# A change to a kernel

A Trainium2 kernel in raw Bass. Each change is traced through the code before it is run; then its result is given, and at the end why.

## The inputs

From the reference program:

~~~python
D_MODEL = 1024
BATCH = 1
SEQ = 512
DEPTH = 1
CHUNK = 64
Q_BLOCK = 128
N_MEM = 256
HEAD_DIM = 64
A_HEADS = 4
A_QK_DIM = HEAD_DIM
A_V_DIM = 2 * HEAD_DIM
B_HEADS = 8
B_DIM = HEAD_DIM
B_LEFT_CHUNKS = 8
B_BAND = B_LEFT_CHUNKS + 1
REL_CLIP = 128
C_HEADS = 4
C_DIM = 128
D_FF = 2816
ROPE_THETA = 10000.0
EPS = 1e-6
NEG = -1e30
N_BRANCH = 3
A_Q = A_HEADS * 2 * A_QK_DIM
A_V = A_HEADS * A_V_DIM
B_W = B_HEADS * B_DIM
C_W = C_HEADS * C_DIM
BRANCH_W = 512
IN_COLS = 2 * A_Q + A_V + 3 * B_W + C_W
_first_inputs = first_inputs
_narrow_inputs = first_inputs
MEM_LEN = 256
NSA_HEADS = 16
NSA_KV_GROUPS = 4
NSA_HPG = NSA_HEADS // NSA_KV_GROUPS
CMP_LEN = 32
CMP_STRIDE = 16
CMP_HIDDEN = 256
SEL_BLOCK = 64
SEL_TOPK = 8
WINDOW = 512
ROPE_THETA_2 = 500000.0
ROPE_DIM = HEAD_DIM // 4
RNN_WIDTH = D_MODEL
RNN_BLOCKS = 16
RNN_BLOCK_DIM = RNN_WIDTH // RNN_BLOCKS
CONV_WIDTH = 4
RGLRU_C = 8.0
XATTN_HEADS = 4
XATTN_WIDTH = XATTN_HEADS * HEAD_DIM
D_FF_2 = 4 * D_MODEL
def setup_inputs(seed=0):
    out = dict(first_inputs(seed))
    for name, value in second_inputs(seed + 1).items():
        if name != "x":
            out[name + "_2"] = value
    return out
def setup_inputs(seed=0):
    import zlib
    import numpy as np
    out = dict(_drawn_inputs(seed))
    spreads = {}
    factors = {'mem_2': 8.0,
     'g_mix_2': 8.0,
     'w_in_2': 8.0,
     'cmp_pos_k_2': 8.0,
     'cmp_pos_v_2': 64.0,
     'w_cmp_k1_2': 8.0,
     'w_cmp_k2_2': 8.0,
     'w_cmp_v1_2': 8.0,
     'w_cmp_v2_2': 8.0,
     'conv_w_2': 64.0,
     'conv_b_2': 64.0,
     'w_rg_a_2': 64.0,
     'b_rg_a_2': 64.0,
     'w_rg_i_2': 64.0,
     'b_rg_i_2': 64.0,
     'rg_lambda_2': 64.0,
     'g_mem_2': 8.0,
     'w_mem_kv_2': 8.0,
     'w_xo_2': 8.0,
     'w_o_2': 8.0,
     'g_mlp_2': 64.0,
     'g_final_2': 8.062,
     'w_up_2': 6.456,
     'w_down_2': 5.896}
    for name, (base, spread) in spreads.items():
        noise = np.random.default_rng([zlib.crc32(name.encode()), seed]).standard_normal(out[name].shape)
        drawn = base * np.exp(spread * noise) if base else spread * noise
        out[name] = __import__('jax').numpy.asarray(drawn.astype(out[name].dtype))
    for name, factor in factors.items():
        out[name] = (out[name] * factor).astype(out[name].dtype)
    return out
~~~

## The kernel

This version passes the check below. Parts that the changes do not touch are left out, as marked.

~~~python
import math
from contextlib import ExitStack
import numpy as np
import concourse.bass as bass
from concourse import mybir
F32 = mybir.dt.float32
F32R = mybir.dt.float32r
ACT = mybir.ActivationFunctionType
ALU = mybir.AluOpType
AX = mybir.AxisListType
P = 128
T = 512
# ... lines 13 to 22 left out
NCMP = 31
NC32 = 32
HD = 64
LAMBDA_INIT = 0.8 - 0.6 * math.exp(-0.3 * 0)
VEC_COLS = {}
# ... lines 28 to 40 left out
for _name, _n in (
    ("ident", 128), ("mask_chunk", 512), ("mask_causal", 512), ("mask_cmp", 128), ("valid", 4),
# ... lines 43 to 48 left out
def shape_constants():
    f = np.float32
    out = np.zeros((P, NCST), f)
    def put(name, a):
        at, n = CST_COLS[name]
        out[: a.shape[0], at:at + n] = a.reshape(a.shape[0], n)
    put("ident", np.eye(P, dtype=f))
    p, c = np.arange(P)[:, None], np.arange(P)[None, :]
    chunk, causal = np.zeros((P, T), f), np.zeros((P, T), f)
    chunk[:, T - P:] = np.where(c // CHUNK > p // CHUNK, NEG, 0)
    causal[:, T - P:] = np.where(c > p, NEG, 0)
    put("mask_chunk", chunk)
    put("mask_causal", causal)
    tok = np.arange(T).reshape(TT, P)
    n = np.arange(NC32)
    ok = (16 * n[None, None, :] + 31 <= tok.T[:, :, None]) & (n < NCMP)[None, None, :]
    put("mask_cmp", np.where(ok, 0, NEG).astype(f))
    put("valid", (tok.T >= 31).astype(f))
    put("pads", (T - 1 - tok.T).astype(f))
    put("pad_cap", np.where(tok.T < T - 1, 0, 3e38).astype(f))
    inv = f(10000.0) ** (-np.arange(32, dtype=f) / f(32))
    ang = tok.T[:, :, None].astype(f) * inv
    cos, sin = np.cos(ang).astype(f), np.sin(ang).astype(f)
    put("cosA", np.concatenate([cos, cos], -1))
    put("sinA", np.concatenate([-sin, sin], -1))
    inv2 = f(1.0) / (f(500000.0) ** (np.arange(0, 16, 2, dtype=f) / f(16)))
    ang = tok.T[:, :, None].astype(f) * inv2
    put("cosN", np.cos(ang).astype(f))
    put("sinN", np.sin(ang).astype(f))
    ang = (np.arange(NCMP) * 16 + 31)[:, None].astype(f) * inv2
    put("cosC", np.cos(ang).astype(f))
    put("sinC", np.sin(ang).astype(f))
    return out
def build(nc, a, out, stop=None):
    ctx = ExitStack()
    with ctx:
        sem = lambda name: ctx.enter_context(nc.semaphore(name))
        top = [16512]
        peak = [0]
        def place(name, shape, dt=F32, at=None):
            size = 4
            for n in shape[1:]:
                size *= n
            off = top[0] if at is None else at
            t = nc.alloc_sbuf_tensor_at(name, shape, dt, offset=off)
            if at is None:
                top[0] += (size + 31) // 32 * 32
                peak[0] = max(peak[0], top[0])
                assert top[0] <= 229344, (name, top[0])
            return t
        xT_at = top[0]
        xT = place("xT", [P, DC, T])
        hH = place("hH", [P, DC, T], F32R)
        hL = place("hL", [P, DC, T], F32R)
        wraw = [place(f"wraw{s}", [P, 2048]) for s in range(2)]
        whi = [place(f"whi{s}", [P, 2048], F32R) for s in range(2)]
        wlo = [place(f"wlo{s}", [P, 2048], F32R) for s in range(2)]
        cst = place("cst", [P, NCST])
        vec = place("vec", [P, NVEC])
        ones = place("ones", [P, P])
        mk_at = top[0]
        mkT = place("mkT", [P, 4, MEM])
        mv = place("mv", [P, MT, 512])
        m2kT = place("m2kT", [P, 2, MEM])
        m2v = place("m2v", [P, MT, 256])
        st = place("st", [P, 96])
        nst = place("nst", [P, 3, TT, 8])
        eps = place("eps", [P, 1])
        gs = place("gs", [P, 8])
        lamw = place("lamw", [P, 8])
        kcT = place("kcT", [P, 2, NC32])
        vcp = place("vcp", [P, 4, HD])
        norm_at = top[0]
        sqb = [place(f"sqb{s}", [P, T]) for s in range(2)]
        acc = place("acc", [P, T])
        htmp = [place(f"htmp{s}", [P, T]) for s in range(2)]
        diag = place("diag", [P, TT, P])
# ... lines 126 to 131 stand in the diff
        of_sq = place("of_sq", [P, T], at=S_at + 8192)
        def C(name):
            at, n = CST_COLS[name]
            return cst[:, at:at + n]
        def V(name, c=0, n=1):
            at, _ = VEC_COLS[name]
            return vec[:, at + c:at + c + n]
        ident = C("ident")
        memx = [place(f"memx{m}", [P, MT, D]) for m in range(2)]
        mH = [place(f"mH{m}", [P, DC, MEM], F32R) for m in range(2)]
        mL = [place(f"mL{m}", [P, DC, MEM], F32R) for m in range(2)]
        tkM = place("tkM", [P, MT, 512])
        xin = place("xin", [P, TT, D], at=top[0])
        assert top[0] + 16384 <= 229344
        top[0] = arena
        gH = place("gH", [P, 16, T], F32R)
        gL = place("gL", [P, 16, T], F32R)
        act_t = [place(f"act_t{s}", [P, T]) for s in range(2)]
        prod = [place(f"prod{s}", [P, T]) for s in range(2)]
        prod_junk = place("junk", [P, D], at=norm_at + 4096 + 2048)
        top[0] = arena
        oT = place("oT", [P, 12, T])
        QZ = [place(f"QZ{s}", [P, T]) for s in range(4)]
        bias2 = [bias, place("bias1", [P, T])]
        PT_at = top[0]
        PT = [place(f"PT{s}", [P, TT, T]) for s in range(2)]
        tk = place("tk", [P, TT, T], at=PT_at)
        rtab = place("rtab", [P, 4, TT, HD], at=PT_at + 8192)
        QT = place("QT", [P, 4, T])
        KT = place("KT", [P, 4, T])
        Vt = place("Vt", [P, TT, 512])
        rt = [place(f"rt{s}", [P, T], at=norm_at + 4096 + 2048 * s) for s in range(2)]
        top[0] = arena + 24576
        oH = [place(f"oH{s}", [P, 4, T], F32R) for s in range(2)]
        oL = [place(f"oL{s}", [P, 4, T], F32R) for s in range(2)]
        y = place("y", [P, DC, T])
        sg = [place(f"sg{s}", [P, T], at=norm_at + 2048 * s) for s in range(2)]
        gt = [place(f"gt{s}", [P, T], at=norm_at + 4096 + 2048 * s) for s in range(2)]
        top[0] = arena
        kcv = place("kcv", [P, 4, T])
        Z = [place(f"Z{s}", [P, 4, T]) for s in range(2)]
        w1c = [place(f"w1c{s}", [P, 16, 256]) for s in range(2)]
        RB = place("RB", [P, 16, 4, NCMP])
        hid = place("hid", [P, 2, 4 * NCMP])
        w2c = place("w2c", [P, 2, 2, HD])
        kct = place("kct", [NCMP, 4, HD])
        crn = place("crn", [NCMP, 4, 4, 8])
        top[0] = arena
        xc = place("xc", [P, DC, T])
        rg = place("rg", [P, DC, T])
        gi = place("gi", [P, DC, T])
        av = place("av", [P, DC, T])
        wrg = [place(f"wrg{s}", [P, DC, P]) for s in range(2)]
        xp = [place(f"xp{s}", [P, T + 4], at=norm_at + 2080 * s) for s in range(2)]
        rt2 = [place(f"rt2{s}", [P, T], at=norm_at + 4160 + 2048 * s) for s in range(2)]
        sp8 = place("sp8", [P, 8, 8], at=norm_at + 8256)
        gg = place("gg", [P, DC, T], at=xT_at)
        sgm = [place(f"sgm{s}", [P, T], at=norm_at + 2080 * s) for s in range(2)]
        yacc = xc
        top[0] = arena + 16384
        QZ2 = [place(f"QZn{s}", [P, T]) for s in range(4)]
        PT2_at = top[0]
        PT2 = [place(f"PTn{s}", [P, TT, T]) for s in range(2)]
        tk2 = place("tk2", [P, TT, T], at=PT2_at)
        rn = [place(f"rn{s}", [P, 8, 8], at=PT2_at + 8192 + 256 * s) for s in range(4)]
        kT2 = place("kT2", [P, 4, T])
        yn = place("yn", [P, DC, T])
        PTc = place("PTc", [P, T])
# ... lines 200 to 206 stand in the diff
        oxH = place("oxH", [P, 2, T], F32R)
        oxL = place("oxL", [P, 2, T], F32R)
        yx = place("yx", [P, DC, T])
        assert top[0] <= arena + 16384 + 8192 + 16384 + 8192
        ps = [ctx.enter_context(nc.psum_tensor(f"ps{b}", [P, T], F32)) for b in range(8)]
        cst_in, x_in, mem_in = sem("cst_in"), sem("x_in"), sem("mem_in")
        w_raw = [sem(f"w_raw{s}") for s in range(2)]
        w_hi = [sem(f"w_hi{s}") for s in range(2)]
        w_lo = [sem(f"w_lo{s}") for s in range(2)]
        slot0_used = sem("slot0_used")
        mm_full = [sem(f"mm_full{b}") for b in range(8)]
        mm_free = [sem(f"mm_free{b}") for b in range(8)]
        pool_cst = sem("pool_cst")
        dve_step, act_step = sem("dve_step"), sem("act_step")
        sq_ready, sq_used = sem("sq_ready"), sem("sq_used")
        stat_full, sd_ready, diag_ready, rr_full = sem("stat_full"), sem("sd_ready"), sem("diag_ready"), sem("rr_full")
        h_tmp, h_hi, h_lo = sem("h_tmp"), sem("h_hi"), sem("h_lo")
        g_hi, g_lo, g_prod = sem("g_hi"), sem("g_lo"), sem("g_prod")
        tok_sq, tok_red, tok_sd, tok_ready = sem("tok_sq"), sem("tok_red"), sem("tok_sd"), sem("tok_ready")
        turn_full, turn_free = sem("turn_full"), sem("turn_free")
        def rows(w):
            return w.rearrange("(c p) n -> p c n", p=P)
        def cols_of(w, base, step, n=256):
            return lambda i: rows(w)[:, :, bass.ds(i * step + base, n)]
        stages = {}
        count = {"k": 0, "b": [0] * 8, "s0": 0}
        def stage(name, its, src, shp, banks, rel):
            stages[name] = dict(its=its, src=src, shp=shp, k0=count["k"], m0=list(count["b"]), rel=rel,
                                s0=count["s0"], name=name)
            count["k"] += its
            for b in banks:
                count["b"][b] += its
            if rel[0] is None:
                count["s0"] += its
        def tok_stage(name, its, w, c0, step=512):
            src = [lambda i, h=h: rows(w)[:, 4 * h:4 * h + 4, bass.ds(i * step + c0, 512)] for h in range(2)]
            n_banks = MT if name in ("mk", "mv", "m2") else TT
            stage(name, its, src, [(4, 512)] * 2, range(n_banks), [None, n_banks - 1])
        def quad_stage(name, its, w, c0, step=512, off=256):
            stage(name, its, [cols_of(w, c0, step), cols_of(w, c0 + off, step)], [(8, 256)] * 2, range(4), [1, 3])
        def down_stage(name, its, w, r0, nk):
            src = [lambda i, s=s: rows(w)[:, r0:r0 + nk, bass.ds(i * 256 + 128 * s, 128)] for s in range(2)]
            stage(name, its, src, [(nk, 128)] * 2, (0, 2), [0, 2])
        def ffn_stages(n, wg, wu, wd):
            for half, (c0, its, nk) in enumerate(((0, 6, 12), (1536, 5, 10))):
                stage(f"up{n}{half}", its, [cols_of(wg, c0, 256), cols_of(wu, c0, 256)], [(8, 256)] * 2, range(4), [1, 3])
                down_stage(f"dn{n}{half}", 4, wd, 12 * half, nk)
        W2 = a["w_in_2"][0]
        tok_stage("mk", 1, a["w_mem_kv"][0], 0)
        tok_stage("mv", 1, a["w_mem_kv"][0], 512)
        tok_stage("m2", 1, a["w_mem_kv_2"][0], 0)
        ffn_stages(1, a["ffn1_wg"][0], a["ffn1_wu"][0], a["ffn1_wd"][0])
        for n, name in enumerate(("aq", "ak", "av", "bq", "bk", "bv", "cq")):
            tok_stage(name, 1, a["w_in"][0], 512 * n)
        for n in range(3):
            wb = a["w_branch"][0, n]
            stage(f"gate{n}", 4, [cols_of(a["w_gate"][0], 1024 * n, 256), cols_of(wb, 0, 256)],
                  [(8, 256), (4, 256)], range(4), [1, 3])
        quad_stage("wo", 2, a["w_out"][0], 0)
        ffn_stages(2, a["ffn2_wg"][0], a["ffn2_wu"][0], a["ffn2_wd"][0])
        quad_stage("kc", 1, W2, 1024)
        quad_stage("gr", 2, W2, 3632)
        quad_stage("xr", 2, W2, 2608)
        quad_stage("m1", 2, W2, 4912 + 1024)
        tok_stage("q", 2, W2, 0)
        tok_stage("ksv", 1, W2, 1536)
        tok_stage("kwv", 1, W2, 2048)
        stage("qx", 1, [cols_of(W2, 4656, 0), cols_of(W2, 2560, 0, 48)], [(8, 256), (8, 48)], (0, 1, 2), [1, 2])
        quad_stage("m0", 2, W2, 4912)
        stage("xo", 1, [cols_of(a["w_xo_2"][0], 0, 0, 512), cols_of(a["w_xo_2"][0], 512, 0, 512)], [(2, 512)] * 2, range(8), [3, 7])
        quad_stage("m2g", 2, W2, 4912 + 2048)
        quad_stage("wo2", 2, a["w_o_2"][0], 0)
        for half in range(2):
            quad_stage(f"mu{half}", 4, a["w_up_2"][0], 2048 * half)
            down_stage(f"md{half}", 4, a["w_down_2"][0], 16 * half, 16)
        LAST = "md1"
        def loop(eng, n, body):
# ... lines 284 to 298 left out
        G0, at = {}, 0
# ... lines 300 to 308 left out
        red0, at = {}, 0
# ... lines 310 to 335 left out
        s_full, s_taken, s_masked, s_exp, s_norm = (sem(x) for x in ("s_full", "s_taken", "s_masked", "s_exp", "s_norm"))
# ... lines 337 to 414 left out
                    pool.dma_start(Z[m][0:64, g, :], src).then_inc(z_in[m], 16)
                    pool.dma_start(Z[m][64:128, g, 0:T - 1], src[:, 1:T]).then_inc(z_in[m], 16)
            pool.wait_ge(vc_done, 1)
            for m in range(2):
                pool.memset(wrg[m][:, :, :], 0.0).then_inc(wrg_zero, 1)
            pool.wait_ge(wrg_zero, 2)
            for m, n in enumerate("ai"):
                w = a[f"w_rg_{n}_2"][0].rearrange("(c b) i j -> b i c j", b=2)
                for b in range(2):
                    pool.dma_start(wrg[m][64 * b:64 * b + 64, :, 64 * b:64 * b + 64], w[b]).then_inc(rg_in, 16)
            if stop in ("xr", "gr", "m1", "q"): return
            pool.wait_ge(y1_done, DC)
            for z in range(4):
                half = slice(64, 128) if z < 2 else slice(0, 64)
                pool.wait_ge(qz_zero, 4 + z)
                pool.memset(QZ2[z][half, :], 0.0).then_inc(qz_zero, 1)
            pool.wait_ge(qz_zero, 8)
            pool.memset(PTc[:, :], 0.0).then_inc(qz_zero, 1)
            if stop in ("m0", "xo", "m2g"): return
            pool.wait_ge(pv_done, PV_RING + attn_at["X"]["M0"])
            pool.wait_ge(spilled, 16)
            pool.dma_start(xT[:, :, :].rearrange("p c t -> p (c t)"), spill).then_inc(spill_back, 16)
            if stop == "wo2": return
            pool_squares(pool, NORM["g_mlp"])
            pool_squares(pool, NORM["g_final"])
        class Order:
            def __init__(self, eng, sem_):
                self.eng, self.sem, self.n, self.i, self.per = eng, sem_, 0, None, 0
            def __call__(self, ins):
                ins.then_inc(self.sem, 1)
                self.n += 1
                self.eng.wait_ge(self.sem, self.n if self.i is None else self.i * self.per + self.n)
            def loop(self, n, per, body):
                if n < 3:
                    for i in range(n):
                        at = self.n
                        body(i)
                        assert self.n == at + per, (self.n - at, per)
                else:
                    at = self.n
                    with self.eng.Fori(0, n) as i:
                        self.i, self.per = i, per
                        body(i)
                        assert self.n == at + per, (self.n - at, per)
                    self.i, self.n = None, at + n * per
        def full(S, b, i):
            return i + (S["m0"][b] + 1)
        def free_before(S, b, i):
            return i + (S["m0"][b] + 1)
        def free_after(S, b, i):
            return i + (S["m0"][b] + 2)
        def act_split(act, S, s, i):
            if S["name"] == LAST and isinstance(i, int) and i == S["its"] - 1:
                return
            act.wait_ge(w_raw[s], i * 16 + 16 * (S["k0"] + 2))
            if S["rel"][s] is None:
                act.wait_ge(slot0_used, i + (S["s0"] + 1))
            else:
                act.wait_ge(mm_full[S["rel"][s]], full(S, S["rel"][s], i))
            act.activation(whi[s][:, :], wraw[s][:, :], ACT.Copy).then_inc(w_hi[s], 1)
        def dve_split(dve, S, s, i):
            if S["name"] == LAST and isinstance(i, int) and i == S["its"] - 1:
                return
            dve.wait_ge(w_hi[s], i + (S["k0"] + 2))
            dve.tensor_tensor(wlo[s][:, :], wraw[s][:, :], f32(whi[s][:, :]), ALU.subtract).then_inc(w_lo[s], 1)
        def last_peeled(S, eng_loop):
            if S["name"] == LAST:
                def run(body):
                    eng_loop(S["its"] - 1, body)
                    body(S["its"] - 1)
                return run
            return lambda body: eng_loop(S["its"], body)
        def step_of(kind, t):
            if kind == "A":
                return t // 8, t % 2, (t % 8) // 2
            if kind == "N":
# ... lines 491 to 496 stand in the diff
            return MEM if kind in ("C", "X") else P * (qt + 1)
        def turned(kind, t):
            return kind != "A" or t % 2 == 1
        def turn_no(kind, t):
            return t // 2 if kind == "A" else t
        def last_of_map(kind, t):
            if kind == "A":
                return t // 8 if t % 8 == 7 else None
            if kind == "N":
                h, r = t // 9, t % 9
                return {0: 3 * h, 4: 3 * h + 1, 8: 3 * h + 2}.get(r)
            return t // 4 if t % 4 == 3 else None
        def pt_of(kind, m, pt):
            if kind == "N":
                return (PTc, pt[0], pt[1])[m % 3]
            return pt[m % 2]
        def group_of(kind, m):
            return m if kind in ("A", "C") else m // 6 if kind == "N" else 0
        def S_(A, i, t):
            return i * A["n"] + (A["S0"] + t)
        def T_(A, i, u):
            return i * A["turns"] + (A["T0"] + u)
        def M_(A, i, m):
            return i * A["maps"] + (A["M0"] + m)
        def O_(A, i, g):
            return i * A["groups"] + (A["O0"] + g)
        def pe_attention(pe, name, q_of, k_of, v_of):
# ... lines 524 to 533 stand in the diff
                        bank = ps[4 + t % 4]
                        pe.wait_ge(s_masked, S_(A, i, t) + (1 - S_RING)) if not (isinstance(i, int) and S_(A, i, t) < S_RING) else None
                        if m == "c":
                            for q in range(TT):
                                mm = pe.matmul(bank[:, q * NC32:(q + 1) * NC32], q_of(i, h, m, q), k_of(i, h, m, NC32), start=True, stop=True)
                        else:
# ... lines 540 to 546 stand in the diff
                        bank = ps[u % 2]
                        pe.wait_ge(s_norm, S_(A, i, t) + 1)
# ... lines 549 to 558 stand in the diff
                        if m is None:
                            continue
                        g = group_of(kind, m)
                        u = turn_no(kind, te)
                        pe.wait_ge(t_free, T_(A, i, u) + (T_RING + 1))
                        if A["groups"] == 1:
                            if m == 0:
                                pe.wait_ge(o_free, O_(A, i, g) + O_RING)
                        elif kind != "N" or m % 6 == 0:
                            pe.wait_ge(o_free, O_(A, i, g) + 1)
                        obank = ps[2 + g % 2]
                        src = pt_of(kind, m, pt)
                        mm = v_of(i, m, src, obank)
                        mm.then_inc(pv_done, 1)
                    if kind == "A" and t >= 0 and t in (11, 15):
                        h = 0 if t == 11 else 1
                        pe.wait_ge(oa_ready, i * 2 + (h + 1))
                        for q in range(TT):
                            mm = pe.transpose(ps[2 + h][:, q * P:(q + 1) * P], of32[:, q * P:(q + 1) * P], ident)
                        mm.then_inc(oa_done, 1)
            loop(pe, A["its"], body)
        def act_attention(act, name, o_to):
# ... lines 581 to 586 stand in the diff
                act.activation(of_sq[:, :], ps[2 + h][:, :], ACT.Square).then_inc(oa_sq, 1)
                act.activation(of32[:, :], ps[2 + h][:, :], ACT.Copy).then_inc(oa_sq, 1)
                act.wait_ge(oa_red, i * 2 + (h + 1))
                act.activation(st[:, 24:28], st[:, 20:24], ACT.Sqrt, bias=eps[:, 0:1], scale=1.0 / P).then_inc(oa_sd, 1)
            def head_store(i, h):
# ... lines 592 to 612 stand in the diff
                        bank = ps[u % 2]
                        te = next(x for x in range(t, A["n"]) if last_of_map(kind, x) is not None)
                        mp = last_of_map(kind, te)
                        dst = pt_of(kind, mp, pt)
                        act.wait_ge(t_full, T_(A, i, u) + 1)
                        act.wait_ge(pv_done, M_(A, i, mp) + (PV_RING - 2 if kind == "N" else PV_RING - 1))
                        if m == "c":
                            act.activation(dst[0:NC32, :], bank[0:NC32, :], ACT.Copy).then_inc(t_free, 1)
                        else:
                            nk = width(kind, m, qt) // P
                            act.activation(dst[:, 0:nk, qt * P:(qt + 1) * P], bank[:, 0:nk * P].rearrange("p (c q) -> p c q", c=nk),
                                           ACT.Copy).then_inc(t_free, 1)
                    if kind == "A":
                        if t in (9, 15):
                            head_output(i, 0 if t == 9 else 1)
                        if t in (11, 15):
                            head_store(i, 0 if t == 11 else 1)
                    elif t >= 0:
                        for te in ((t - 4, t - 3, t - 2, t - 1, t) if t == A["n"] - 1 else (t - 4,)):
                            mp = last_of_map(kind, te) if te >= 0 else None
                            if mp is None:
                                continue
                            g = group_of(kind, mp)
                            if kind == "C" or (kind == "N" and mp % 6 == 5) or (kind in "BX" and mp == 1):
                                act.wait_ge(pv_done, M_(A, i, mp) + (PV_RING + 1))
                                act.activation(o_to(i, g), ps[2 + g % 2][:, :], ACT.Copy).then_inc(o_free, 1)
            loop(act, A["its"], body)
        def dve_attention(dve, order, name, stage_in, mask_of, gate_of=None):
            kind = name[0]
            A = attn_at[name]
            def body(i):
                stage_in(i)
                for slot in range(A["n"] + 1):
                    if slot < A["n"]:
# ... lines 647 to 653 stand in the diff
                            v = s_[:, 0:n].rearrange("p (q k) -> p q k", q=TT)
                            order(dve.tensor_reduce(st[:, 32:36], v, AX.X, ALU.max))
                            dve.tensor_tensor(v, v, st[:, 32:36].unsqueeze(2).broadcast_to([P, TT, NC32]), ALU.subtract).then_inc(s_masked, 1)
                        else:
                            if kind == "B" and qt == 0:
                                dve.wait_ge(bias_ready, i * 2 + (t // 4 + 1))
                            dve.sem_inc(s_taken, 1)
                            neg_max = st[:, 8 + t % 4:9 + t % 4]
                            scored = dve.tensor_tensor_reduce(s_[:, 0:n], ps[4 + t % 4][:, 0:n], mask_of(t, n), -1.0,
                                                              0.0 if m == "w" and qt < TT - 1 else 3e38, ALU.add, ALU.min, neg_max)
                            if m == "w" and qt == TT - 1:
                                order(scored)
                                order(dve.tensor_scalar(st[:, 52 + t % 4:53 + t % 4], neg_max, 0.0, None, ALU.min))
                                scored = dve.tensor_tensor(neg_max, neg_max, C("pad_cap")[:, qt:qt + 1], ALU.min)
                            scored.then_inc(s_masked, 1)
                    t = slot - 1
# ... lines 670 to 676 stand in the diff
                            v = s_[:, 0:n].rearrange("p (q k) -> p q k", q=TT)
                            order(dve.tensor_reduce(st[:, 36:40], v, AX.X, ALU.add))
                            order(dve.reciprocal(st[:, 40:44], st[:, 36:40]))
                            order(dve.tensor_tensor(st[:, 44:48], st[:, 40:44], gate_of(i, h, m, None), ALU.mult))
                            dve.tensor_tensor(v, v, st[:, 44:48].unsqueeze(2).broadcast_to([P, TT, NC32]), ALU.mult).then_inc(s_norm, 1)
                        else:
                            if m == "w":
                                order(dve.scalar_tensor_tensor(st[:, 12 + c:13 + c], st[:, 48 + c:49 + c], C("pads")[:, qt:qt + 1],
                                                               st[:, 12 + c:13 + c], ALU.mult, ALU.add))
# ... lines 686 to 692 stand in the diff
                                                  ALU.mult, ALU.mult).then_inc(s_norm, 1)
                            else:
                                dve.tensor_scalar(s_[:, 0:n], s_[:, 0:n], st[:, 16 + c:17 + c], None, ALU.mult).then_inc(s_norm, 1)
                                if kind == "A":
                                    dve.wait_ge(s_norm, S_(A, i, t) + 1)
                    if kind == "A" and t in (10, 15):
                        h = 0 if t == 10 else 1
                        dve.wait_ge(oa_sq, i * 4 + (2 * h + 2))
                        dve.tensor_reduce(st[:, 20:24], of_sq[:, :].rearrange("p (q d) -> p q d", q=TT), AX.X, ALU.add).then_inc(oa_red, 1)
                        dve.wait_ge(oa_sd, i * 2 + (h + 1))
                        order(dve.reciprocal(st[:, 28:32], st[:, 24:28]))
                        v = of32[:, :].rearrange("p (q d) -> p q d", q=TT)
                        dve.tensor_tensor(v, v, st[:, 28:32].unsqueeze(2).broadcast_to([P, TT, P]), ALU.mult).then_inc(oa_ready, 1)
            order.loop(A["its"], A["order"], body)
        def attention_over(eng, name):
            A = attn_at[name]
            eng.wait_ge(t_free, T_RING + A["T0"] + A["its"] * A["turns"])
            eng.wait_ge(o_free, O_RING + A["O0"] + A["its"] * A["groups"])
        def mm3(pe, o, lh, ll, rh, rl, start, stop):
            pe.matmul(o, lh, rh, start=start, stop=False)
            pe.matmul(o, lh, rl, start=False, stop=False)
            return pe.matmul(o, ll, rh, start=False, stop=stop)
        def pe_cols(pe, S, banks, rh, rl, ready, n=T, width_=P):
            def body(i):
                for s in range(2):
                    nk, nc_ = S["shp"][s]
                    pe.wait_ge(w_lo[s], i + (S["k0"] + 1))
                    for g, b in enumerate(banks[s]):
                        pe.wait_ge(mm_free[b], free_before(S, b, i))
                        for kc in range(nk):
                            at = kc * nc_ + g * P
                            if g == 0:
                                ready(pe, s, kc)
                            mm = mm3(pe, ps[b][:, 0:n], whi[s][:, at:at + P], wlo[s][:, at:at + P],
                                     rh(i, s, kc), rl(i, s, kc), kc == 0, kc == nk - 1)
                        mm.then_inc(mm_full[b], 1)
            loop(pe, S["its"], body)
        def pe_toks(pe, S, i, lh, ll, ready, tiles=TT):
            for s in range(2):
                pe.wait_ge(w_lo[s], i + (S["k0"] + 1))
                for t in range(tiles):
                    if s == 0:
                        pe.wait_ge(mm_free[t], free_before(S, t, i))
                    for k in range(4):
                        kc = 4 * s + k
                        if t == 0:
                            ready(pe, s, kc)
                        a_, b_ = lh[:, kc, t * P:(t + 1) * P], ll[:, kc, t * P:(t + 1) * P]
                        wh, wl = whi[s][:, k * 512:(k + 1) * 512], wlo[s][:, k * 512:(k + 1) * 512]
                        mm = mm3(pe, ps[t][:, :], a_, b_, wh, wl, kc == 0, kc == 7)
                    if s == 1:
                        mm.then_inc(mm_full[t], 1)
                if s == 0:
                    mm.then_inc(slot0_used, 1)
        def pe_norm(pe, name):
            j = NORM[name]
            pe.wait_ge(sq_used, 2 + 8 * (j + 1))
            for q in range(TT):
                mm = pe.matmul(ps[4][:, q:q + 1], acc[:, q * P:(q + 1) * P], ones[:, 0:1], start=True, stop=True)
            mm.then_inc(stat_full, 1)
            pe.wait_ge(diag_ready, j + 1)
            pe.matmul(ps[5][:, :], ones[:, :], diag[:, :, :].rearrange("p a b -> p (a b)"), start=True, stop=True).then_inc(rr_full, 1)
        def pe_turn(pe, name, cols, nchunks, tiles=TT, src=None):
            t0, c0 = PREP[name]
            if name == "m2":
                pe.wait_ge(mm_free[1], free_after(stages["m2"], 1, 0))
            else:
                pe.wait_ge(tok_ready, t0 + tiles)
            for c in range(nchunks):
                if c0 + c >= 4:
                    pe.wait_ge(turn_free, c0 + c - 3)
                for t in range(tiles):
                    mm = pe.transpose(ps[4 + (c0 + c) % 4][:, t * P:(t + 1) * P], cols(t, c), ident)
                mm.then_inc(turn_full, 1)
        def hset_ready(name):
            j = HSET[name]
            def ready(pe, s, kc):
# ... lines 770 to 822 left out
        def pe_compress(pe):
# ... lines 824 to 839 left out
            for aa in range(2):
                mm = pe.transpose(ps[6][:, 256 + aa * NC32:256 + aa * NC32 + NCMP],
                                  kct[:, 2 * aa:2 * aa + 2, :].rearrange("p g d -> p (g d)"), ident[0:NCMP, 0:NCMP])
# ... lines 843 to 852 left out
        def _(pe):
            pe.wait_ge(cst_in, 32)
            pe.wait_ge(x_in, 32)
            for c in range(DC):
                if c >= 2:
                    pe.wait_ge(xt_ready, c - 1)
                for t in range(TT):
                    mm = pe.transpose(ps[6 + c % 2][:, t * P:(t + 1) * P], xin[:, t, c * P:(c + 1) * P], ident)
                mm.then_inc(x_turned, 1)
            for m in range(2):
                pe.wait_ge(mem_norm_ready, m + 1)
                for c in range(0, DC, 2):
# ... lines 865 to 867 left out
                    for d in range(2):
                        for t in range(MT):
                            mm = pe.transpose(ps[n % 4][:, (2 * d + t) * P:(2 * d + t + 1) * P],
                                              memx[m][:, t, (c + d) * P:(c + d + 1) * P], ident)
# ... lines 872 to 985 left out
            for c in range(DC):
# ... lines 987 to 989 left out
                for t in range(TT):
                    mm = pe.transpose(ps[6 + c % 2][:, t * P:(t + 1) * P], htmp[c % 2][:, t * P:(t + 1) * P], ident)
                mm.then_inc(out_turned, 1)
        def act_norm_scale(act, name):
            j = NORM[name]
            act.wait_ge(stat_full, j + 1)
            act.activation(st[:, 0:4], ps[4][:, 0:4], ACT.Sqrt, bias=eps[:, 0:1], scale=1.0 / D).then_inc(sd_ready, 1)
# ... lines 997 to 1035 left out
        def act_quad(act, name, evac, after=None):
# ... lines 1037 to 1046 left out
        def act_tok_norm(act, name, tiles, heads, tkb):
# ... lines 1048 to 1058 left out
            for t in range(tiles):
                act.wait_ge(tok_red, r0 + t + 1)
                act.activation(nst[:, 1, t, 0:heads], nst[:, 0, t, 0:heads],
                               ACT.Sqrt, bias=eps[:, 0:1], scale=heads / 512.0).then_inc(tok_sd, 1)
# ... lines 1063 to 1074 left out
        def _(act):
# ... lines 1076 to 1079 left out
            for m in range(2):
                for t in range(MT):
                    order(act.activation(prod_junk[:, 0:D], memx[m][:, t, :], ACT.Square, accum_out=st[:, 64 + 2 * m + t:65 + 2 * m + t]))
                act.activation(st[:, 68 + 2 * m:70 + 2 * m], st[:, 64 + 2 * m:66 + 2 * m], ACT.Sqrt, bias=eps[:, 0:1], scale=1.0 / D).then_inc(mem_sd, 1)
# ... lines 1084 to 1115 left out
            act.activation(lamw[:, 2:4], lamw[:, 0:2], ACT.Exp).then_inc(lam_exp, 1)
# ... lines 1117 to 1150 left out
            for n in range(3):
                S = stages[f"gate{n}"]
                def body(i, S=S, n=n):
                    for g in range(2):
                        act.wait_ge(mm_full[g], full(S, g, i))
                        act.wait_ge(mm_free[2 + g], free_before(S, 2 + g, i))
                        act.activation(sg[g][:, :], ps[g][:, :], ACT.Sigmoid,
                                       bias=vec[:, bass.ds(i * 2 + (VEC_COLS["b_gate"][0] + 8 * n + g), 1)]).then_inc(mm_free[g], 1)
# ... lines 1159 to 1199 left out
            act.activation(kcT[:, :, 0:NCMP], ps[6][:, 256:256 + 2 * NC32].rearrange("p (a n) -> p a n", a=2)[:, :, 0:NCMP], ACT.Copy)
# ... lines 1201 to 1211 left out
            act.activation(sp8[:, 1, :], sp8[:, 0, :], ACT.Exp, scale=-1.0).then_inc(sp_exp, 1)
            for c in range(DC):
                for m, (t, n) in enumerate(((rg, "b_rg_a"), (gi, "b_rg_i"))):
                    act.wait_ge(rg_full, 2 * c + m + 1)
                    act.activation(t[:, c, :], ps[4 + 2 * (c % 2) + m][:, :], ACT.Sigmoid, bias=V(n, c)).then_inc(rg_sig, 1)
            act.wait_ge(sp_ready, 1)
            act.wait_ge(rg_sig, 16)
            for c in range(DC):
                act.activation(av[:, c, :], rg[:, c, :], ACT.Exp, scale=sp8[:, 6, c:c + 1]).then_inc(rg_a, 1)
# ... lines 1221 to 1303 left out
        def dve_norm_scale(dve, order, name):
            j = NORM[name]
            dve.wait_ge(sd_ready, j + 1)
            order(dve.reciprocal(st[:, 4:8], st[:, 0:4]))
            dve.tensor_tensor(diag[:, :, :], ident.unsqueeze(1).broadcast_to([P, TT, P]),
                              st[:, 4:8].unsqueeze(2).broadcast_to([P, TT, P]), ALU.mult).then_inc(diag_ready, 1)
# ... lines 1310 to 1360 left out
        def dve_tok_norm(dve, order, name, tiles, heads, tkb, rope=None):
# ... lines 1362 to 1369 left out
            for t in range(tiles):
# ... lines 1371 to 1377 left out
                else:
                    order(dve.tensor_tensor(v, v, r, ALU.mult))
                    c_ = rtab[:, rope, t, :].unsqueeze(1).broadcast_to([P, heads, HD])
                    s_ = rtab[:, rope + 1, t, :].unsqueeze(1).broadcast_to([P, heads, HD])
# ... lines 1382 to 1384 left out
                    dve.tensor_tensor(t2[:, :, 0:32], v[:, :, 32:64], s_[:, :, 0:32], ALU.mult)
                    order(dve.tensor_tensor(t2[:, :, 32:64], v[:, :, 0:32], s_[:, :, 32:64], ALU.mult))
                    dve.tensor_tensor(v, t1, t2, ALU.add).then_inc(tok_ready, 1)
        def dve_tok_rope(dve, order, name, stage_name, i):
            S = stages[stage_name]
            for t in range(TT):
# ... lines 1391 to 1394 left out
                s_ = C("sinN")[:, 8 * t:8 * t + 8].unsqueeze(1).broadcast_to([P, 8, 8])
                for n, (x_, f_) in enumerate(((x1, c_), (x2, s_), (x2, c_), (x1, s_))):
# ... lines 1397 to 1404 left out
        def _(dve):
            order = Order(dve, dve_step)
            for b in range(8):
                dve.memset(st[:, 80 + b:81 + b], 0.0).then_inc(mm_free[b], 1)
            dve.memset(st[:, 88:89], 0.0).then_inc(t_free, T_RING)
            dve.memset(st[:, 89:90], 0.0).then_inc(pv_done, PV_RING)
            dve.memset(st[:, 90:91], 0.0).then_inc(o_free, O_RING)
            dve.memset(st[:, 91:92], 0.0).then_inc(g_prod, 2)
# ... lines 1413 to 1420 left out
            for m in range(2):
                dve.wait_ge(mem_sd, m + 1)
                order(dve.reciprocal(st[:, 72 + 2 * m:74 + 2 * m], st[:, 68 + 2 * m:70 + 2 * m]))
                for t in range(MT):
                    ins = dve.tensor_scalar(memx[m][:, t, :], memx[m][:, t, :], st[:, 72 + 2 * m + t:73 + 2 * m + t], None, ALU.mult)
# ... lines 1426 to 1566 left out
            s_ = C("sinC")[0:NCMP, :].unsqueeze(1).broadcast_to([NCMP, 4, 8])
            r_ = [crn[:, n, :, :] for n in range(4)]
            for n, (x_, f_) in enumerate(((x1, c_), (x2, s_), (x2, c_), (x1, s_))):
# ... lines 1570 to 1710 left out
        at, n = VEC_COLS[name]
# ... lines 1712 to 1729 left out
    at = np.clip(np.arange(P)[:, None] + T - P - np.arange(T)[None, :], -P, P) + P
# ... lines 1731 to 1744 left out
~~~

## The check

Each version is built for the chip and then run in the instruction-level simulator with its race detector on. The run must end, and the outputs must be finite and agree with the reference within bounds. A version can fail by a data race, a semaphore race, a deadlock, NaN or inf, wrong values, a read of memory that it has not written, or a refusal by the build. The simulator fills memory that was never written with NaN and refuses most reads of bytes that still belong to an earlier tile.

## Change 1, to the kernel above

~~~diff
--- before.py
+++ after.py
@@ -126,6 +126,7 @@
         arena = top[0]
         S_at = norm_at
         Sm = [place(f"Sm{s}", [P, T], at=S_at + 2048 * s) for s in range(4)]
+        Sm.append(place("Sm4", [P, T], at=S_at + 8192))
         bias = place("bias", [P, T], at=S_at + 8192)
         vst = place("vst", [P, TT, P], at=S_at + 10240)
         of32 = place("of32", [P, T], at=S_at + 10240)
@@ -200,7 +201,6 @@
         ng = place("ng", [P, TT, 48])
         qx = place("qx", [P, 2, T])
         ox = place("ox", [P, 2, T])
-        assert top[0] <= 229344
         q2 = place("q2", [P, DC, T], at=xT_at)
         v2 = place("v2", [P, TT, 512], at=mk_at)
         top[0] = arena + 16384
@@ -491,6 +491,10 @@
                 h, r = t // 9, t % 9
                 return (h, "c", 0) if r == 0 else (h, "s" if r < 5 else "w", (r - 1) % 4)
             return t // 4, 0, t % 4
+        def lag_of(kind):
+            return 4 if kind in "NX" else 3
+        def S_of(kind, t):
+            return Sm[t % (lag_of(kind) + 1)]
         def width(kind, m, qt):
             if m == "c":
                 return 4 * NC32
@@ -524,10 +528,11 @@
             kind = name[0]
             A = attn_at[name]
             pt = PT2 if kind in "NX" else PT
+            lag = lag_of(kind)
             stage0 = A["stage0"]
             def body(i):
                 pe.wait_ge(staged, i + (stage0 + 1))
-                for slot in range(A["n"] + 3):
+                for slot in range(A["n"] + lag):
                     if slot < A["n"]:
                         t = slot
                         h, m, qt = step_of(kind, t)
@@ -540,7 +545,7 @@
                             n = width(kind, m, qt)
                             mm = pe.matmul(bank[:, 0:n], q_of(i, h, m, qt), k_of(i, h, m, n), start=True, stop=True)
                         mm.then_inc(s_full, 1)
-                    t = slot - 3
+                    t = slot - lag
                     if t >= 0 and turned(kind, t):
                         h, m, qt = step_of(kind, t)
                         u = turn_no(kind, t)
@@ -549,10 +554,10 @@
                         pe.wait_ge(t_free, T_(A, i, u) + 1)
                         if m == "c":
                             for q in range(TT):
-                                mm = pe.transpose(bank[0:NC32, q * P:(q + 1) * P], Sm[t % 4][:, q * NC32:(q + 1) * NC32], ident)
+                                mm = pe.transpose(bank[0:NC32, q * P:(q + 1) * P], S_of(kind, t)[:, q * NC32:(q + 1) * NC32], ident)
                         else:
                             for kc in range(width(kind, m, qt) // P):
-                                mm = pe.transpose(bank[:, kc * P:(kc + 1) * P], Sm[t % 4][:, kc * P:(kc + 1) * P], ident)
+                                mm = pe.transpose(bank[:, kc * P:(kc + 1) * P], S_of(kind, t)[:, kc * P:(kc + 1) * P], ident)
                         mm.then_inc(t_full, 1)
                     for te in ((t - 2, t - 1, t) if t == A["n"] - 1 else (t - 2,)):
                         m = last_of_map(kind, te) if te >= 0 else None
@@ -581,6 +586,7 @@
             kind = name[0]
             A = attn_at[name]
             pt = PT2 if kind in "NX" else PT
+            lag = lag_of(kind)
             def head_output(i, h):
                 act.wait_ge(pv_done, M_(A, i, h) + (PV_RING + 1))
                 act.wait_ge(oa_done, i * 2 + h) if not (isinstance(i, int) and i * 2 + h == 0) else None
@@ -592,21 +598,21 @@
                 act.wait_ge(oa_done, i * 2 + (h + 1))
                 act.activation(oT[:, i * 2 + h, :], ps[2 + h][:, :], ACT.Copy, scale=gs[:, 0:1]).then_inc(o_free, 1)
             def body(i):
-                for slot in range(A["n"] + 2):
+                for slot in range(A["n"] + lag - 1):
                     if slot < A["n"]:
                         t = slot
                         h, m, qt = step_of(kind, t)
                         n = width(kind, m, qt)
                         act.wait_ge(s_masked, S_(A, i, t) + 1)
                         if m == "c":
-                            act.activation(Sm[t % 4][:, 0:n], Sm[t % 4][:, 0:n], ACT.Exp).then_inc(s_exp, 1)
+                            act.activation(S_of(kind, t)[:, 0:n], S_of(kind, t)[:, 0:n], ACT.Exp).then_inc(s_exp, 1)
                         else:
                             if m == "w":
                                 at = (52 if qt == TT - 1 else 8) + t % 4
                                 act.activation(st[:, 48 + t % 4:49 + t % 4], st[:, at:at + 1], ACT.Exp)
-                            act.activation(Sm[t % 4][:, 0:n], Sm[t % 4][:, 0:n], ACT.Exp, bias=st[:, 8 + t % 4:9 + t % 4],
+                            act.activation(S_of(kind, t)[:, 0:n], S_of(kind, t)[:, 0:n], ACT.Exp, bias=st[:, 8 + t % 4:9 + t % 4],
                                            scale=-1.0, accum_out=st[:, 12 + t % 4:13 + t % 4]).then_inc(s_exp, 1)
-                    t = slot - 2
+                    t = slot - (lag - 1)
                     if t >= 0 and turned(kind, t):
                         h, m, qt = step_of(kind, t)
                         u = turn_no(kind, t)
@@ -647,7 +653,7 @@
                         t = slot
                         h, m, qt = step_of(kind, t)
                         n = width(kind, m, qt)
-                        s_ = Sm[t % 4]
+                        s_ = S_of(kind, t)
                         dve.wait_ge(s_full, S_(A, i, t) + 1)
                         if m == "c":
                             order(dve.tensor_tensor(s_[:, 0:n], ps[4 + t % 4][:, 0:n], C("mask_cmp"), ALU.add))
@@ -670,7 +676,7 @@
                     if t >= 0:
                         h, m, qt = step_of(kind, t)
                         n = width(kind, m, qt)
-                        s_ = Sm[t % 4]
+                        s_ = S_of(kind, t)
                         c = t % 4
                         dve.wait_ge(s_exp, S_(A, i, t) + 1)
                         if m == "c":
@@ -686,7 +692,7 @@
                             order(dve.reciprocal(st[:, 16 + c:17 + c], st[:, 12 + c:13 + c]))
                             if kind == "A" and m == 1:
                                 order(dve.tensor_tensor(st[:, 16 + c:17 + c], st[:, 16 + c:17 + c], gs[:, 3:4], ALU.mult))
-                                dve.scalar_tensor_tensor(s_[:, 0:n], s_[:, 0:n], st[:, 16 + c:17 + c], Sm[(t - 1) % 4][:, 0:n],
+                                dve.scalar_tensor_tensor(s_[:, 0:n], s_[:, 0:n], st[:, 16 + c:17 + c], S_of(kind, t - 1)[:, 0:n],
                                                          ALU.mult, ALU.add).then_inc(s_norm, 1)
                             elif kind == "N":
                                 dve.tensor_scalar(s_[:, 0:n], s_[:, 0:n], st[:, 16 + c:17 + c], gate_of(i, h, m, qt),
~~~

### Trace

1. Hunks in order.
- Placement: `Sm4`, [P,T] at S_at+8192, appended to `Sm`.
- The assert `top[0] <= 229344` after `ox` is removed.
- `lag_of` gives 4 for N and X, else 3. `S_of` gives `Sm[t % (lag+1)]`.
- PE: slots n+3 become n+lag; the transposed t becomes slot-lag; operands go through `S_of`. Semaphores s_full, s_norm, t_free, t_full, o_free, pv_done.
- ACT: slots n+2 become n+lag-1; exp in place on `S_of`; the copied t becomes slot-(lag-1).
- DVE: front and back use `S_of`; the A-map pair uses `S_of(kind, t-1)`. DVE slots stay n+1.

2. Space and bytes. Relative to norm_at: sqb 0..4096, acc 4096..6144, htmp 6144..10240, diag 10240..12288, arena at 12288. `Sm4` is 8192..10240, inside that region, and leaves `top` alone. It shares bytes with bias, of_sq, htmp[1], the end of prod_junk and sp8 (8256..8512). The removed assert is repeated inside `place` after each growing allocation, so no bound is lost. The name Sm4 differs from Sm0..Sm3.

3. Do kinds A, B and C change? Lag 3 gives t%4, n+3 PE slots and n+2 ACT slots, and `S_of(kind, t-1)` is `Sm[(t-1)%4]`. These reduce to the old code exactly, so `Sm4` is never touched while bias (B) or of_sq (A) is live.

4. Does the DVE overwrite a buffer that the PE still reads? For N, front t=5 writes Sm0 after `dve.wait_ge(s_full, S_(A, i, t) + 1)`. PE score 5 is issued in slot 5. Slot 4 transposed t=0 from Sm0. The Trainium skill's TensorE page states that matmuls start and complete in program order, and a transpose is a matmul, so s_full for 5 covers transpose 0. Later in the trip: front 35 writes Sm0, score 35 follows slot 34, which transposed 30, also Sm0. Ring 5 matches lag 4.

5. Loop edges. t restarts at 0 for each i. PE slots n..n+3 transpose n-4..n-1 before the next trip scores t=0, so the first front of the next trip is behind all old reads, even where n is not a multiple of 5. N followed by X meets the same condition, since the PE's N body drains first.

6. Score banks are ps[4+t%4], still a ring of four. The PE waits s_masked at S+t+1-S_RING. S_RING's value is not printed; neither it nor the bank index changes. With the value 4 that the four banks suggest, score 4 waits for front 0, which has finished reading ps4. The deeper lag concerns Sm only, because nothing reads the score bank after masking.

7. Do the four statistic columns now wrap too early? The columns 8, 12, 16, 48, 52 + t%4 are consumed in DVE back t, which runs in DVE slot t+1. Back 0 precedes fronts 2, 3 and 4. ACT exp 4 rewrites col 12 only after s_masked(4), and DVE back 1 and back 2 lie in between, whose own orders waited; back 0's read of col 12 was ordered by its `order(dve.reciprocal…)`. The PE lag does not enter.

8. Progress of transposes and copies. ACT slot 3 does exp 3, then waits t_full(0). PE slot 4 scores 4, needing s_masked(0), then transposes 0, needing s_norm(0). DVE back 0 is in DVE slot 1, behind s_full(1) and s_exp(0), both already produced. PE transpose u waits `t_free, T_(A, i, u) + 1`; with the ring of two banks u%2 this means copy u-2, done in ACT slot u+1, while the PE is in slot u+4. ACT slot u+1 needs exp u+1 and the transpose u-2 from PE slot u+2. No cycle.

9. PV and output. The PE runs the map ending at te in slot te+6 (before te+5), after copy te from ACT slot te+3. ACT reads the output bank when its t is te+4, slot te+7 (before te+6). Both moved by one. ACT's wait before refilling PT: for N, mp needs map mp-3. The w map starting at 9h+5 is copied in ACT slot 9h+8 and needs the map ending 9h-1, whose PV is in PE slot 9h+5. That PE slot transposes 9h+1 and needs copy 9h-1 from ACT slot 9h+2, earlier. The s map: ACT slot 9h+4 needs PE slot 9h+1, also earlier. For X, `mp == 1` closes the output, so two maps and n=8; the two PT buffers are reused only in the next trip, after the drain.

10. Last slots. N or X: PE last slot is n+3, t=n-1, and the tuple (t-2,t-1,t) runs there. ACT last slot is n+2, t=n-1, and its five-entry tuple runs there. If ACT waits on the final pv_done, the PE at n+3 needs only copy n-1, which ACT has issued before its output loop. Counts of t_free, pv_done, o_free and s_* per trip are unchanged, so `attention_over` holds. The DVE body keeps the same number of `order` calls, so its per-trip assertion holds.

11. Does another user of 8192..10240 live during N or X? sp8 is last read in print by ACT's `scale=sp8[:, 6, c:c + 1]` before the recurrence, whose stages gr and xr precede q; the consumers of rg_a are left out. The htmp users belong to norms before `kc` or after `wo2`. QZn, PTn, tk2, rn, kT2 and ng lie in the arena. sgm ends at 4160. Pool's later squares use sqb and acc, 0..6144. The N mask callback is left out, so it stays unread whether it names bias; a B table there would have no visible writer in N.

12. First reads of Sm4: DVE front 4 writes columns 0:n before exp, normalisation and transpose read the same n. Width is 128*(qt+1), or 128 for c, or 256 for X, and the transposes cover n/128 chunks (c: four of 32). Nothing unwritten is read. For N, t=9 (c) lands in Sm4 and uses in-place broadcasts only, legal as in other buffers.

13. Could staging of trip i+1 depend on the old lag? The DVE leaves its body after back n-1, up to four transposes before the PE finishes instead of three. Staging could touch tk2 or rn, which share bytes with PTn; the DVE already left before the last PVs in the old version, so such a write would need an explicit wait. Those lines are left out.

14. Weighing. Ring size, lag and both consumer offsets move together, and no printed line breaks. The riskiest new access is the DVE's write of Sm[t%5], closed by the s_full wait behind the PE's in-order transpose of t-5; next is the alias with sp8 and bias, which the phase order separates. The forecast is a pass, with residual doubt in the unseen staging and mask callbacks.

Verdict before the run: it passes the check (chance of passing: 87 in 100).

### Result

The version passed the check.

## Why change 1 passed

A near version read memory that it had not written, or went out of bounds:

~~~text
RuntimeError: Attempt to read data for sbuf tensor Vt_114 (id: 71) accessed memory that's potentially conflicting with
  - Sm4_82 (line 93, 
~~~

From that version to this one:

~~~diff
--- before.py
+++ after.py
@@ -127,5 +127,5 @@
         S_at = norm_at
         Sm = [place(f"Sm{s}", [P, T], at=S_at + 2048 * s) for s in range(4)]
-        Sm.append(place("Sm4", [P, T], at=229344 - 2048))
+        Sm.append(place("Sm4", [P, T], at=S_at + 8192))
         bias = place("bias", [P, T], at=S_at + 8192)
         vst = place("vst", [P, TT, P], at=S_at + 10240)
@@ -163,5 +163,4 @@
         Vt = place("Vt", [P, TT, 512])
         rt = [place(f"rt{s}", [P, T], at=norm_at + 4096 + 2048 * s) for s in range(2)]
-        print("B1", 229344 - top[0])
         top[0] = arena + 24576
         oH = [place(f"oH{s}", [P, 4, T], F32R) for s in range(2)]
@@ -203,5 +202,4 @@
         qx = place("qx", [P, 2, T])
         ox = place("ox", [P, 2, T])
-        print("B2", 229344 - top[0])
         q2 = place("q2", [P, DC, T], at=xT_at)
         v2 = place("v2", [P, TT, 512], at=mk_at)
@@ -495,5 +493,5 @@
             return t // 4, 0, t % 4
         def lag_of(kind):
-            return 3 if kind == "A" else 4
+            return 4 if kind in "NX" else 3
         def S_of(kind, t):
             return Sm[t % (lag_of(kind) + 1)]
~~~

The easiest place to break was the fifth score buffer. Every attention kind shares `Sm`, but `Sm4` has no bytes of its own. `place("Sm4", [P, T], at=S_at + 8192)` puts it over `bias`, `of_sq`, `htmp[1]` and `sp8`. `return 4 if kind in "NX" else 3` keeps it unused in A, B and C, where `of_sq` and `bias` are live. In N and X the lag and the ring grow together. Front 5 writes `Sm0` after `s_full` of score 5, which the PE issues after transpose 0. The Trainium skill's TensorE page says matmuls complete in program order.

The near version differed in both deciding lines. It put `Sm4` in the last 2048 bytes below 229344 and used `return 3 if kind == "A" else 4`, so in its code B and C index it too. Its message says a read of `Vt` met memory conflicting with `Sm4`. The two therefore share bytes near the top, and the reader is likely B's staging copy. The message names neither the reading instruction nor the phase. The rule is the simulator's refusal to read bytes that another tensor has since claimed. Using window placement with the near version's lag rule would have let B's scores overwrite `bias`; not run.

On a chip. No chip run of this version is shown, and a pass in the simulator leaves that open.

The trace in hindsight. The forecast was right. Step 4 decided it, with step 3 keeping A, B and C off `Sm4`.

Step 11 is false in "sgm ends at 4160": the second `sgm` starts at 2080 and holds 2048 bytes, so it ends at 4128. Neither value reaches 8192. Step 2's list leaves out `rt2[1]`, which spans 6208 to 8256 and so overlaps `Sm4` by 64 bytes. It belongs to the recurrence phase, as `sp8` does.

Step 7 is false in saying that all five statistic columns are consumed in DVE back t. Columns 8 and 52 + t%4 are read by ACT's exp t, as `bias=st[:, 8 + t % 4:9 + t % 4]` and through `at`. Its conclusion holds, because DVE back t waits `s_exp` of t before the DVE's front t+4 rewrites them.

Step 6 guessed `S_RING`, and step 8 takes `T_RING` as two. Steps 11 and 13 rested on left-out mask, recurrence and staging lines. The pass settles those doubts for the simulator only.

To carry over. When a software pipeline gets one more ring buffer placed over existing memory, list every tensor on those bytes by phase and check that only phases where all are dead can index the new buffer. Then check that ring size and consumer lag grew together.
